# A change to a kernel

A Trainium2 kernel in Tile. Each change is traced through the code before it is run; then its result is given, and at the end why.

## The inputs

From the reference program:

~~~python
D_MODEL = 1024
BATCH = 1
SEQ = 1024
DEPTH = 1
MEM_LEN = 256
FOX_HEADS = 8
FOX_HEAD_DIM = 64
DSA_HEADS = 8
DSA_HEAD_DIM = 64
IDX_HEADS = 8
IDX_DIM = 64
MEM_HEADS = 4
MEM_HEAD_DIM = 128
BRANCH_WIDTH = 512
N_BRANCHES = 3
D_FF = 2816
ROPE_THETA = 10000.0
Q_BLOCK = 128
TOPK_MAX = 256
EPS = 1e-6
SPLIT_SIZES = (
    BRANCH_WIDTH, BRANCH_WIDTH, BRANCH_WIDTH,
    FOX_HEADS,
    BRANCH_WIDTH, DSA_HEAD_DIM, DSA_HEAD_DIM,
    IDX_HEADS * IDX_DIM, IDX_DIM, IDX_HEADS,
    BRANCH_WIDTH,
    N_BRANCHES * D_MODEL,
)
SPLIT_POINTS = tuple(int(v) for v in np.cumsum(SPLIT_SIZES)[:-1])
D_IN = int(sum(SPLIT_SIZES))
kernel_name = "hybrid_fox_dsa_mem_macaron"
_drawn_inputs = setup_inputs
def setup_inputs(seed: int = 0) -> dict:
    key = jax.random.key(seed)
    ks = jax.random.split(key, 24)
    f32 = jnp.float32
    def w(k, shape, fan_in):
        return jax.random.normal(k, shape, f32) * fan_in ** -0.5
    def gain(k, shape):
        return 1.0 + 0.02 * jax.random.normal(k, shape, f32)
    L = DEPTH
    return {
        "x": jax.random.normal(ks[0], (BATCH, SEQ, D_MODEL), f32),
        "mem": jax.random.normal(ks[1], (BATCH, MEM_LEN, D_MODEL), f32),
        "positions": jnp.broadcast_to(jnp.arange(SEQ, dtype=jnp.int32), (BATCH, SEQ)),
        "ffn1_norm": gain(ks[2], (L, D_MODEL)),
        "ffn1_w_gate": w(ks[3], (L, D_MODEL, D_FF), D_MODEL),
        "ffn1_w_up": w(ks[4], (L, D_MODEL, D_FF), D_MODEL),
        "ffn1_w_down": w(ks[5], (L, D_FF, D_MODEL), D_FF),
        "mix_norm": gain(ks[6], (L, D_MODEL)),
        "mem_norm": gain(ks[7], (L, D_MODEL)),
        "w_in": w(ks[8], (L, D_MODEL, D_IN), D_MODEL),
        "b_forget": 3.0 + 0.5 * jax.random.normal(ks[9], (L, FOX_HEADS), f32),
        "fox_q_norm": gain(ks[10], (L, FOX_HEAD_DIM)),
        "fox_k_norm": gain(ks[11], (L, FOX_HEAD_DIM)),
        "dsa_q_norm": gain(ks[12], (L, DSA_HEAD_DIM)),
        "dsa_k_norm": gain(ks[13], (L, DSA_HEAD_DIM)),
        "mem_q_norm": gain(ks[14], (L, MEM_HEAD_DIM)),
        "mem_k_norm": gain(ks[15], (L, MEM_HEAD_DIM)),
        "w_mem_kv": w(ks[16], (L, D_MODEL, 2 * BRANCH_WIDTH), D_MODEL),
        "w_branch": w(ks[17], (L, N_BRANCHES, BRANCH_WIDTH, D_MODEL), BRANCH_WIDTH),
        "w_out": w(ks[18], (L, D_MODEL, D_MODEL), D_MODEL),
        "ffn2_norm": gain(ks[19], (L, D_MODEL)),
        "ffn2_w_gate": w(ks[20], (L, D_MODEL, D_FF), D_MODEL),
        "ffn2_w_up": w(ks[21], (L, D_MODEL, D_FF), D_MODEL),
        "ffn2_w_down": w(ks[22], (L, D_FF, D_MODEL), D_FF),
    }
def setup_inputs(seed=0):
    import zlib
    import numpy as np
    out = dict(_drawn_inputs(seed))
    spreads = {}
    factors = {'ffn1_norm': 5.7,
     'mix_norm': 6.339,
     'mem_norm': 8.0,
     'fox_q_norm': 8.0,
     'fox_k_norm': 8.0,
     'dsa_q_norm': 8.0,
     'dsa_k_norm': 8.0,
     'mem_q_norm': 8.0,
     'mem_k_norm': 8.0,
     'ffn2_norm': 7.286}
    for name, (base, spread) in spreads.items():
        noise = np.random.default_rng([zlib.crc32(name.encode()), seed]).standard_normal(out[name].shape)
        drawn = base * np.exp(spread * noise) if base else spread * noise
        out[name] = __import__('jax').numpy.asarray(drawn.astype(out[name].dtype))
    for name, factor in factors.items():
        out[name] = (out[name] * factor).astype(out[name].dtype)
    return out
~~~

## The kernel

This version passes the check below. Parts that the changes do not touch are left out, as marked.

~~~python
import math
import numpy as np
import concourse.bass as bass
import concourse.tile as tile
from concourse import mybir
from concourse.masks import make_causal_mask, make_identity
F32 = mybir.dt.float32
F32R = mybir.dt.float32r
BF16 = mybir.dt.bfloat16
I32 = mybir.dt.int32
AF = mybir.ActivationFunctionType
OP = mybir.AluOpType
# ... lines 13 to 15 left out
P = 128
S = 1024
D = 1024
NT = S // P
# ... lines 20 to 25 left out
TAKEN = -3e38
C_FQ, C_FK, C_FV, C_FF = 0, 512, 1024, 1536
C_DQ, C_DK, C_IQ, C_IK, C_MQ, C_G = 1544, 2056, 2184, 2696, 2768, 3280
class _Engine:
# ... lines 30 to 41 left out
    def _cost(self, op, n, a, k):
        if self._n == "PE":
# ... lines 44 to 56 left out
class _Chain:
    def __init__(self, gen, deps=(), start=0.0):
        self.gen, self.deps, self.t, self.done, self.gate, self.n = gen, list(deps), start, False, None, 0
class _Flow:
    LAT, SAME = 0.2, 0.13
    def __init__(self, nc):
        self.clk = {"PE": 0.0, "ACT": 0.0, "DVE": 0.0}
        self.t = self.dma = self.margin = 0.0
        self.T = _Engine(self, nc.tensor, "PE")
        self.A = _Engine(self, nc.scalar, "ACT")
        self.V = _Engine(self, nc.vector, "DVE")
        self.last = None
    def charge(self, eng, cost):
        wait = self.LAT if self.last != eng else 0.0 if eng == "PE" else self.SAME
        start = max(self.clk[eng], self.t + wait)
        self.clk[eng] = self.t = start + cost
        self.last = eng
    def sync(self):
        self.t = self.clk["PE"]
    def arrival(self):
        self.dma = max(self.dma, self.clk["PE"]) + 1.5
        return self.dma + 4.0
    def _step(self, c):
        self.t, self.last = max(c.t, *(d.t for d in c.deps)) if c.deps else c.t, None
        try:
# ... lines 82 to 86 left out
            c.t = self.t + self.margin if r is None else r
        except StopIteration:
            c.t, c.done = self.t, True
    def run(self, chains, width=3, filler=None, background=None, slack=0.0, pace=None, margin=0.0):
        self.margin = margin
        chains = list(chains)
        now = self.clk["PE"]
        for c in chains:
            c.t = max(c.t, now)
        while chains:
            chains = [c for c in chains if not c.done]
            if not chains:
                break
            if background is not None and not background.done and background.t <= self.clk["PE"]:
                self._step(background)
                continue
            ready = [c for c in chains[:width] if all(d.done for d in c.deps) and (c.gate is None or c.gate())]
            when = lambda c: max([c.t] + [d.t for d in c.deps])
            pick = next((c for c in ready if when(c) <= self.clk["PE"] + slack), None)
            if pick is None and filler is not None and not filler.done and (pace is None or pace()):
                filler.t = max(filler.t, 0.0)
                if filler.t <= self.clk["PE"] + slack:
                    pick = filler
            if pick is None:
                others = [c for c in (filler, background) if c is not None and not c.done]
                if ready:
                    pick = min(ready, key=when)
                elif others:
                    pick = min(others, key=when)
                else:
                    raise RuntimeError("chains wait for one another")
            self._step(pick)
        self.sync()
LAG = 1
PACE, RESERVE = 4, 4
def trunk_layer_kernel(
    tc, x, mem, positions, ffn1_norm, ffn1_w_gate, ffn1_w_up, ffn1_w_down, mix_norm, mem_norm,
    w_in, b_forget, fox_q_norm, fox_k_norm, dsa_q_norm, dsa_k_norm, mem_q_norm, mem_k_norm,
    w_mem_kv, w_branch, w_out, ffn2_norm, ffn2_w_gate, ffn2_w_up, ffn2_w_down, out, dbg=None,
    phases=None,
):
    nc = tc.nc
    fl = _Flow(nc)
    T, A, V = fl.T, fl.A, fl.V
    chain = _Chain
    x, mem, out = x[0], mem[0], out[0]
    w_in, w_mem_kv, w_branch, w_out = w_in[0], w_mem_kv[0], w_branch[0], w_out[0]
    def plain(ap):
        return ap.bitcast(F32) if ap.dtype == F32R else ap
    def load(o, i):
        nc.sync.dma_start(plain(o), plain(i))
    def store(o, i):
        nc.sync.dma_start(plain(o), plain(i))
    def pool(name, bufs=1, **kw):
# ... lines 141 to 144 left out
    wp = pool("wp")
    ps = pool("ps", space=PSUM)
    ident = const.tile([P, P], F32, name="ident")
    make_identity(nc, ident)
    identb = const.tile([P, P], BF16, name="identb")
    nc.vector.tensor_copy(identb, ident)
    trif = const.tile([P, P], F32, name="trif")
    make_causal_mask(nc, trif, -BIG)
    trib = const.tile([P, P], BF16, name="trib")
    nc.vector.tensor_copy(trib, trif)
    banks = {"pool": ps, "single": 4}
    def bank(name="bank"):
        return banks["pool"].tile([P, 512], F32, tag="a", name=name, bufs=banks["single"])
# ... lines 158 to 162 left out
    def split(high, low, v):
        A.copy(high, v)
        V.tensor_sub(low, v, high.bitcast(F32))
    def weights(src, shape, pool_=None, tag="w", bufs=3, factor=None):
        pool_ = pool_ or wp
        keep = fl.t, fl.last
        st = wp.tile(shape, F32, tag="wS", name="wS", bufs=2)
        for d, s in src if isinstance(src, list) else [(st, src)]:
            load(st[d] if isinstance(src, list) else d, s)
        wh = pool_.tile(shape, F32R, tag=tag + "H", name="wH", bufs=bufs)
        wl = pool_.tile(shape, F32R, tag=tag + "L", name="wL", bufs=bufs)
        if factor is not None:
            V.tensor_mul(st, st, factor)
        split(wh, wl, st)
        fl.t, fl.last = keep
        return wh, wl
    def rsqrt_mean(tp, v, n):
        shape = list(v.shape)
        V.tensor_scalar(v, v, 1.0 / n, EPS, op0=OP.mult, op1=OP.add)
        y = tp.tile(shape, F32, tag="rs_y", name="rs_y", bufs=3)
        a = tp.tile(shape, F32, tag="rs_a", name="rs_a", bufs=3)
        V.tensor_scalar(y.bitcast(I32), v.bitcast(I32), -0.5, 1597466476.0, op0=OP.mult, op1=OP.add)
# ... lines 185 to 187 left out
        V.scalar_tensor_tensor(a, a, k1 / k2 ** 0.5, a, op0=OP.add, op1=OP.mult)
        V.scalar_tensor_tensor(y, a, k0, y, op0=OP.add, op1=OP.mult)
        V.tensor_mul(a, y, y)
        V.scalar_tensor_tensor(a, a, -0.5, v, op0=OP.mult, op1=OP.mult)
        V.scalar_tensor_tensor(y, a, 1.5, y, op0=OP.add, op1=OP.mult)
# ... lines 193 to 197 left out
    def norm_rows(tp, row, gain, uh, ul, t):
        sq = tp.tile([P, D], F32, tag="nsq", name="nsq", bufs=2)
        v = tp.tile([P, 1], F32, tag="nv", name="nv", bufs=3)
        A.activation(sq, row, AF.Square, accum_out=v)
# ... lines 202 to 204 left out
        for c in range(2):
            pt = bank("nT")
            for k in range(4):
                T.transpose(pt[:, k * P:(k + 1) * P], sq[:, (4 * c + k) * P:(4 * c + k + 1) * P], ident)
            keep = fl.t
            hs = uh[:, 4 * c:4 * c + 4, t * P:(t + 1) * P]
            ls = ul[:, 4 * c:4 * c + 4, t * P:(t + 1) * P]
            split(hs, ls, pt.rearrange("p (k t) -> p k t", k=4))
            if c == 0:
                fl.t = keep
    def mm3(pt, terms, first, last):
        n = len(terms)
        for i, (a, b) in enumerate(terms):
            T.matmul(pt, a, b, start=first and i == 0, stop=last and i == n - 1)
    class Block:
        def __init__(self, bp, srcs, ncols, bufs=5, tag="b", out=None):
            self.bp, self.srcs, self.ncols, self.bufs, self.tag, self.out = bp, srcs, ncols, bufs, tag, out
            self.ws, self.ready = [None] * len(srcs), [0.0] * len(srcs)
        def fetch(self, n=None):
            kper = 1024 // self.ncols
            for j in range(len(self.srcs) if n is None else min(n, len(self.srcs))):
                if self.ws[j] is None:
                    self.ws[j] = weights(self.srcs[j], [P, kper, self.ncols], self.bp, self.tag, self.bufs)
                    self.ready[j] = fl.arrival()
        def step(self, uh, ul, t, consume, after=None):
            self.fetch()
            if fl.clk["PE"] < self.ready[0]:
                yield self.ready[0]
            if after is not None:
                after.fetch(self.bufs - len(self.srcs))
            pt = self.out(t) if self.out else bank("tm")
            kper = 1024 // self.ncols
            for k in range(NK):
# ... lines 238 to 240 left out
                mm3(pt[:, :self.ncols], [(a, wh), (a, wl), (b, wh)], k == 0, k == NK - 1)
                if after is not None and k % kper == kper - 1:
                    after.fetch(self.bufs - len(self.srcs) + k // kper + 1)
            yield from consume(t, pt)
    def col_srcs(w, c0, ncols):
        kper = 1024 // ncols
        return [
            w[i * kper * P:(i + 1) * kper * P, c0:c0 + ncols].rearrange("(k p) f -> p k f", p=P)
            for i in range(NK // kper)
        ]
    def block_chains(blocks, uh, ul, nt, deps=None):
        cs = []
        for i, (b, consume) in enumerate(blocks):
            nxt = blocks[i + 1][0] if i + 1 < len(blocks) else None
            for t in range(getattr(consume, "first", 0), nt):
                cs.append(chain(b.step(uh, ul, t, consume, nxt if t == nt - 1 else None),
                                deps[t] if deps and i == 0 else getattr(consume, "deps", ())))
        return cs
    class FeedForward:
        def __init__(self, tp, uh, ul, h, w_gate, w_up, w_down):
            self.tp, self.uh, self.ul, self.h = tp, uh, ul, h
            self.w = (w_gate[0], w_up[0], w_down[0])
            self.got = {}
        def fetch(self, kind, f):
            if (kind, f) not in self.got:
# ... lines 266 to 269 left out
                self.got[kind, f] = r
            return self.got[kind, f]
        def mms(self, i, f, pt, cs):
            wh, wl = self.fetch(i, f)
            for k in range(NK):
                for n, (w, u) in enumerate(((wh, self.uh), (wh, self.ul), (wl, self.uh))):
                    for c in cs:
                        T.matmul(pt[:, c * 512:(c + 1) * 512], w[:, k], u[:, k, c * 512:(c + 1) * 512],
                                 start=k == 0 and n == 0, stop=k == NK - 1 and n == 2)
        def act(self, pts, c, hh, hl):
            sl = slice(c * 512, (c + 1) * 512)
            s = self.tp.tile([P, 512], F32, tag="silu", name="silu", bufs=2)
            A.activation(s, pts[0][:, sl], AF.Silu)
            V.tensor_mul(s, s, pts[1][:, sl])
            split(hh[:, sl], hl[:, sl], s)
        def hid_tiles(self):
            return [self.tp.tile([P, S], F32R, tag=n, name=n, bufs=3) for n in ("hh", "hl")]
# ... lines 287 to 315 left out
        def middle(self):
# ... lines 317 to 319 left out
            for f in range(1, NF):
                def ahead(f=f):
# ... lines 322 to 334 left out
        def last(self, t, then):
# ... lines 336 to 342 left out
    dq_s = scratch("dq_s", [2, 8, 64, S])
# ... lines 344 to 353 left out
    o_s = scratch("o_s", [3, 4, P, S])
    r_s = scratch("r_s", [3, 8, NT, P])
    vB_s = scratch("vB_s", [P, NT, P])
    mask_s = dram.tile([NT, P, S], BF16, name="mask_s")
    def head_norm(tp, pt, nh, bufs=4):
# ... lines 359 to 369 left out
    def turn(tp, xn, scale=None):
        pt = bank("turn")
        for j in range(4):
            T.transpose(pt[:, j * P:(j + 1) * P], xn[:, j * P:(j + 1) * P], ident)
# ... lines 374 to 376 left out
        if scale is None:
            split(thf, tlf, pt)
        else:
            A.activation(thf, pt, AF.Identity, scale=scale)
            V.scalar_tensor_tensor(tlf, pt, scale, thf.bitcast(F32), op0=OP.mult, op1=OP.subtract)
        return th, tl
    def store_pairs(dst, t, parts):
        for i, th in enumerate(parts):
            store(dst[i].rearrange("(a b) d t -> (b d) a t", b=2)[:, :, t * P:(t + 1) * P], th)
    def mem_keys(tp):
        def consume(t, pt):
            xn = head_norm(tp, pt, 4, 2)
            yield
            for i, v in enumerate(turn(tp, xn)):
                store(km_s[:, :, i].rearrange("h p m -> p h m")[:, :, t * P:(t + 1) * P], v)
        return consume
    def mem_values(tp):
        def consume(t, pt):
            th = tp.tile([P, 4, P], F32R, tag="th", name="th", bufs=2)
            tl = tp.tile([P, 4, P], F32R, tag="tl", name="tl", bufs=2)
            split(th, tl, pt.rearrange("p (h d) -> p h d", h=4))
            for i, v in enumerate((th, tl)):
                store(vm_s[:, :, i, t].rearrange("h p d -> p h d"), v)
            yield
        return consume
    def rope_tables(tmp, pi, cs, sn, ang, k, r):
# ... lines 403 to 411 left out
        c1 = 6.28125
        c2 = float(np.float32(round((2 * math.pi - c1) * 2**20) / 2**20))
        c3 = float(2 * math.pi - c1 - c2)
        magic = 12582912.0
        for dst, shift in ((sn, 0.0), (cs, 0.25)):
            yield
            V.tensor_scalar(k, ang, 1.0 / (2 * math.pi), shift, op0=OP.mult, op1=OP.add)
            V.tensor_scalar(k, k, magic, magic, op0=OP.add, op1=OP.subtract)
            V.scalar_tensor_tensor(r, k, -c1, ang, op0=OP.mult, op1=OP.add)
            V.scalar_tensor_tensor(r, k, -c2, r, op0=OP.mult, op1=OP.add)
            V.scalar_tensor_tensor(r, k, -c3, r, op0=OP.mult, op1=OP.add)
# ... lines 423 to 425 left out
            A.activation(dst, r, AF.Sin)
# ... lines 427 to 433 left out
    def rotate(tp, o, xv, cv, sv0, sv1, n, op1=OP.add):
        t2 = tp.tile([P, n, 2, 32], F32, tag="hx", name="rot2", bufs=4)
        V.tensor_tensor(o, xv, cv, op=OP.mult)
        V.tensor_tensor(t2[:, :, 0], xv[:, :, 1], sv0, op=OP.mult)
        V.tensor_tensor(t2[:, :, 1], xv[:, :, 0], sv1, op=OP.mult)
        if op1 == OP.add:
# ... lines 440 to 443 left out
    def log_sigmoid(z, parts):
        a, e, s2, q = parts
        V.scalar_tensor_tensor(a, z, -1.0, z, op0=OP.mult, op1=OP.max)
        A.activation(e, a, AF.Exp, scale=-1.0)
# ... lines 448 to 452 left out
        for d in (15, 13, 11, 9, 7, 5, 3):
            V.scalar_tensor_tensor(q, q, 1.0 / d, s2, op0=OP.add, op1=OP.mult)
        V.scalar_tensor_tensor(q, q, 1.0, a, op0=OP.add, op1=OP.mult)
        V.tensor_scalar_min(e, z, 0.0)
        V.scalar_tensor_tensor(q, q, -2.0, e, op0=OP.mult, op1=OP.add)
        return q
    class Gates:
        def __init__(self, uh, ul):
            self.u, self.got, self.tp = (uh, ul), {}, None
        def fetch(self, d):
            if d < 24 and d not in self.got:
                c0 = C_G + d * P
                self.got[d] = weights(w_in[:, c0:c0 + P].rearrange("(k p) f -> p k f", p=P), [P, NK, P])
        def work(self):
# ... lines 467 to 469 left out
            for d in range(24):
                self.fetch(d + 2)
                wh, wl = self.got.pop(d)
                for c in range(2):
                    sl = slice(c * 512, (c + 1) * 512)
                    pt = bank("gate")
                    for k in range(NK):
                        if k == NK // 2:
                            yield
                        mm3(pt, [(wh[:, k], uh[:, k, sl]), (wh[:, k], ul[:, k, sl]), (wl[:, k], uh[:, k, sl])],
                            k == 0, k == NK - 1)
                    keep = fl.t
                    sg = self.tp.tile([P, 512], F32, tag="sg", name="sg", bufs=2)
                    A.activation(sg, pt, AF.Tanh, scale=0.5)
                    store(g_s[d][:, sl], sg)
                    yield keep
    def select(sp, t):
        n = (t + 1) * P
        wk = sp.tile([P, S], F32, tag="work", name="wk", bufs=3)[:, :n]
# ... lines 489 to 491 left out
        junk = sp.tile([P, S], BF16, tag="junk", name="junk", bufs=1)[:, :n]
        m, k, fm, nf = [sp.tile([P, 1], I32, tag=nm, name=nm, bufs=3) for nm in ("sm", "sk", "sf", "sn")]
        cnt = sp.tile([P, 1], F32, tag="scnt", name="scnt", bufs=3)
        V.memset(m, 0)
        thr = 511.0 - n
        A.activation(junk, wk, AF.Sign, accum_out=cnt)
        V.tensor_scalar(k, cnt, thr, -1.0, op0=OP.is_ge, op1=OP.mult)
        V.tensor_scalar(fm, k, 0x7FFFFFFF, None, op0=OP.bitwise_xor)
        for b in range(30, -1, -1):
            V.scalar_tensor_tensor(nf, m, 1 << b, fm, op0=OP.bitwise_or, op1=OP.bitwise_xor)
            yield
            A.activation(junk, wk, AF.Sign, bias=nf.bitcast(F32)[:, 0:1], accum_out=cnt)
            V.tensor_scalar(k, cnt, thr, float(1 << b), op0=OP.is_ge, op1=OP.mult)
            V.tensor_tensor(m, m, k, op=OP.bitwise_or)
        V.tensor_tensor(nf, m, fm, op=OP.bitwise_xor)
        V.tensor_scalar(nf, nf, -2147483648, None, op0=OP.bitwise_xor)
        lo = nf.bitcast(F32)
        y = sp.tile([P, S], BF16, tag="sy", name="sy", bufs=1)[:, :n]
        q = sp.tile([P, S], BF16, tag="sq", name="sq", bufs=1)[:, :n]
        c2 = sp.tile([P, 4], F32, tag="sc2", name="sc2", bufs=2)
        V.tensor_scalar(y, wk, lo[:, 0:1], 0.0, op0=OP.is_gt, op1=OP.add, accum_out=c2[:, 0:1])
        yield
        V.tensor_scalar(y, wk, lo[:, 0:1], 3e38, op0=OP.is_le, op1=OP.mult)
        V.tensor_tensor_reduce(out=q, in0=y, in1=wk, scale=1.0, scalar=3e38, op0=OP.add, op1=OP.min,
                               accum_out=c2[:, 1:2])
        yield
        V.tensor_scalar(c2[:, 0:1], c2[:, 0:1], 255.5, None, op0=OP.is_gt)
        V.copy_predicated(lo, c2[:, 0:1].bitcast(I32), c2[:, 1:2])
        V.tensor_scalar(y, wk, lo[:, 0:1], 0.0, op0=OP.is_gt, op1=OP.add, accum_out=c2[:, 2:3])
        V.tensor_scalar(c2[:, 3:4], c2[:, 2:3], -1.0, 256.0, op0=OP.mult, op1=OP.add)
        yield
        V.tensor_scalar(q, wk, lo[:, 0:1], None, op0=OP.is_equal)
        yield
        one = sp.tile([P, 1], F32, tag="one", name="one", bufs=1)
        V.memset(one, 1.0)
        V.tensor_tensor_scan(wk, one.to_broadcast([P, n]), q, 0.0, OP.mult, OP.add)
        yield
        V.scalar_tensor_tensor(q, wk, c2[:, 3:4], q, op0=OP.is_le, op1=OP.mult)
        V.tensor_tensor(y, y, q, op=OP.add)
        mk = sp.tile([P, S], BF16, tag="mk", name="mk", bufs=1)[:, :n]
        V.tensor_scalar(mk, y, 1.0, BIG, op0=OP.subtract, op1=OP.mult)
        store(mask_s[t][:, :n], mk)
        yield
    def store_sums(tp, sums, dst):
        V.reciprocal(sums, sums)
        yield
        rt = bank("rT")
        T.transpose(rt[0:8, 0:P], sums, ident)
# ... lines 540 to 622 stand in the diff
    def load_k(tp, parts):
        ks = []
        for i in range(2):
            t = tp.tile([P, S], F32R, tag=f"ks{i}", name=f"ks{i}", bufs=2)
            for b in range(2):
                load(t[b * 64:(b + 1) * 64], parts[i])
            ks.append(t)
        return ks
    def load_v(tp, src):
        t = tp.tile([P, NT, P], F32R, tag="vs", name="vs", bufs=2)
        load(t, src)
        return t
    def fox_head(tp, h):
        cb = tp.tile([P, S], F32, tag="cb", name="cb", bufs=2)
        def operands():
            r = (load_q(tp, fq_s, h), *load_k(tp, (fk_s[0, h], fk_s[1, h])), load_v(tp, fv_s[h]))
            load(cb, c_s[h].partition_broadcast(P))
# ... lines 640 to 647 stand in the diff
        ql = tp.tile([P, S], F32R, tag="vs", name="vs", bufs=2)
        km = tp.tile([P, 2, MEM], F32R, tag="ks0", name="km", bufs=2)
        vm = tp.tile([P, 2, 2, P], F32R, tag="ks1", name="vm", bufs=2)
        load(qh, mq_s[0, h])
        load(ql, mq_s[1, h])
        load(km, km_s[h])
        load(vm, vm_s[h])
        sums = tp.tile([P, NT], F32, tag="sums", name="sums", bufs=3)
        fl.t = max(fl.t, fl.clk["PE"]) + 4.0
        yield
        for cp in range(2):
            po = None
            for ch in (2 * cp, 2 * cp + 1):
                prs = []
                sp = bank("spm")
                for t in (2 * ch, 2 * ch + 1):
                    sl = slice(t * P, (t + 1) * P)
                    mm3(sp[:, (t % 2) * MEM:(t % 2 + 1) * MEM],
                        [(qh[:, sl], km[:, 0]), (qh[:, sl], km[:, 1]), (ql[:, sl], km[:, 0])], True, True)
                ns = tp.tile([P, S], F32, tag="ns", name="ns", bufs=4)
                nmx = tp.tile([P, 2], F32, tag="nmx", name="nmx", bufs=4)
                V.reduce_max(nmx, sp.rearrange("p (a m) -> p a m", a=2), axis=AX.X)
                V.tensor_scalar_mul(nmx, nmx, -scale)
                for i in range(2):
                    A.activation(ns[:, i * MEM:(i + 1) * MEM], sp[:, i * MEM:(i + 1) * MEM], AF.Exp,
                                 bias=nmx[:, i:i + 1], scale=scale, accum_out=sums[:, 2 * ch + i:2 * ch + i + 1])
                yield
                pt = bank("pT")
                for kb in range(2):
                    for i in range(2):
                        T.transpose(pt[:, (2 * kb + i) * P:(2 * kb + i + 1) * P],
                                    ns[:, i * MEM + kb * P:i * MEM + (kb + 1) * P], ident)
                ph = tp.tile([P, 512], F32R, tag="ph", name="ph", bufs=3)
                pl = tp.tile([P, 512], F32R, tag="pl", name="pl", bufs=3)
                split(ph, pl, pt)
                yield
                if po is None:
                    po = bank("po")
                o0 = (ch - 2 * cp) * 256
                for kb in range(2):
                    va, vb = vm[:, 0, kb], vm[:, 1, kb]
                    ks = slice(kb * 256, (kb + 1) * 256)
                    mm3(po[:, o0:o0 + 256], [(va, ph[:, ks]), (va, pl[:, ks]), (vb, ph[:, ks])], kb == 0, kb == 1)
            os = tp.tile([P, 512], F32, tag="os", name="os", bufs=2)
            A.copy(os, po)
            store(o_s[2, h][:, cp * 512:(cp + 1) * 512], os)
        yield from store_sums(tp, sums, r_s[2, h])
    def branch(tp, n, os_, first, dst):
        got = {}
        def fetch(dp):
            if dp < 4 and dp not in got:
                got[dp] = weights(w_branch[n][:, dp * 256:(dp + 1) * 256].rearrange("(k p) f -> p k f", p=P), [P, 4, 256])
        fetch(0)
        fetch(1)
        for dp in range(4):
            fetch(dp + 2)
            wh, wl = got.pop(dp)
            for c in range(2):
                for d in (2 * dp, 2 * dp + 1):
# ... lines 707 to 713 left out
                    pt = bank("br")
                    for k in range(4):
                        oh, ol = os_[k]
                        mm3(pt, [(wh[:, k, ds_], oh[:, sl]), (wh[:, k, ds_], ol[:, sl]), (wl[:, k, ds_], oh[:, sl])],
                            k == 0, k == 3)
                    keep = fl.t
                    V.scalar_tensor_tensor(g, g, 1.0, pt, op0=OP.add, op1=OP.mult)
                    if not first:
                        V.tensor_add(g, g, m)
                    if dst is None:
                        store(mg_s[d][:, sl], g)
                    else:
                        hv, lv = dst[0][:, d, sl], dst[1][:, d, sl]
                        A.activation(hv, g, AF.Identity, scale=0.5)
                        V.scalar_tensor_tensor(lv, g, 0.5, hv.bitcast(F32), op0=OP.mult, op1=OP.subtract)
                    yield keep
    def o_loaded(op, n, k):
        f = op.tile([P, S], F32, tag="oR", name="oR", bufs=2)
        w = 2 if n < 2 else 1
        for b in range(w):
            load(f[b * P // w:(b + 1) * P // w],
                 r_s[n, w * k + b].rearrange("t q -> (t q)").partition_broadcast(P // w))
        return weights(o_s[n, k], [P, S], op, "o", 8, f)
    up = pool("u", side="right")
    uh = up.tile([P, NK, S], F32R, name="uh")
    ul = up.tile([P, NK, S], F32R, name="ul")
# ... lines 740 to 746 left out
    rows = [h[:, NT - 2 + t] for t in range(2)]
    for t in range(2):
        load(rows[t], mem[t * P:(t + 1) * P, :])
    load(mgain, mem_norm[0].partition_broadcast(P))
    gain = gain_row(nmp, ffn1_norm)
    for t in range(NT - 2):
        load(h[:, t], x[t * P:(t + 1) * P, :])
    blocks = [(Block(mkp, col_srcs(w_mem_kv, 0, 512), 512, 4), mem_keys(mkp)),
              (Block(mkp, col_srcs(w_mem_kv, 512, 512), 512, 4), mem_values(mkp))]
    mnorm = [chain(norm_rows(nmp, rows[t], mgain, mh, ml, t)) for t in range(2)]
    def x_norm(t):
        if t >= NT - 2:
            load(h[:, t], x[t * P:(t + 1) * P, :])
        yield from norm_rows(nmp, h[:, t], gain, uh, ul, t)
    xnorm = [chain(x_norm(t), [mnorm[t - NT + 2]] if t >= NT - 2 else ()) for t in range(NT)]
    kv = block_chains(blocks, mh, ml, 2, [[c] for c in mnorm])
    fl.run(mnorm + xnorm[:2] + kv[:1] + xnorm[2:4] + kv[1:2] + xnorm[4:5] + kv[2:3] + xnorm[5:6] + kv[3:] + xnorm[6:],
           width=3)
    mkp.release()
    nmp.release()
    tp = pool("ffn1")
    ff = FeedForward(tp, uh, ul, h, ffn1_w_gate, ffn1_w_up, ffn1_w_down)
    fl.run([chain(ff.first())])
    gfx, gfk, gmx, gmk = [vec.tile([P, 1], F32, name=n) for n in ("gfx", "gfk", "gmx", "gmk")]
    for dst, src in ((gfx, fox_q_norm), (gfk, fox_k_norm)):
        for b in range(2):
            load(dst[b * 64:(b + 1) * 64], src[0].unsqueeze(1))
    load(gmx, mem_q_norm[0].unsqueeze(1))
    load(gmk, mem_k_norm[0].unsqueeze(1))
    V.tensor_mul(gmx, gmx, gmk)
    V.tensor_mul(gfx, gfx, gfk)
    bf = vec.tile([P, 8], F32, name="bf")
    load(bf, b_forget[0].partition_broadcast(P))
    g_dq, g_dk = [vec.tile([P, 64], F32, name=n) for n in ("g_dq", "g_dk")]
# ... lines 781 to 786 left out
    def narrow_srcs():
        r = []
        for i in range(2):
            rws = w_in[i * 512:(i + 1) * 512]
            r.append([((slice(None), slice(None), slice(d0, d0 + n)),
                       rws[:, c0:c0 + n].rearrange("(k p) f -> p k f", p=P))
                      for d0, c0, n in ((0, C_DK, 128), (128, C_IK, 120), (248, C_FF, 8))])
        return r
    nps = []
    def narrow_out(t):
        while len(nps) < 2:
            nps.append(banks2("nar"))
# ... lines 799 to 802 left out
    def to_mix(t):
        store(h_s[t], h[:, t])
        yield from norm_rows(tp, h[:, t], gain2, uh, ul, t)
# ... lines 806 to 809 left out
    lastc = [chain(ff.last(t, to_mix)) for t in range(NT)]
    nch = block_chains([(nb, narrow)], uh, ul, NT, [[c] for c in lastc])
    order = lastc[:3]
    for t in range(NT):
        order += [nch[t]] + lastc[t + 3:t + 4]
    fl.run(order, width=4)
# ... lines 816 to 820 left out
    tp = pool("proj")
    tmp = pool("narrow")
    gates.tp = sgp
    gates_f = chain(gates.work())
# ... lines 825 to 827 left out
    ikk = [tp.tile([P, S], F32R, name=f"ikk{i}") for i in range(2)]
    mk_block = lambda c0: Block(blk, col_srcs(w_in, c0, 512), 512)
    mq_block = mk_block(C_MQ)
    mq_block.fetch()
    def prepare():
        ab = [sel.tile([P, 4, 256], F32, tag="work", name="ab", bufs=3) for _ in range(2)]
        for i in range(2):
            A.copy(ab[i].rearrange("p t c -> p (t c)"), nps[i])
# ... lines 836 to 838 left out
        for i in range(2):
            ts = slice(4 * i, 4 * i + 4)
            split(vB[:, ts, 0:64], vB[:, ts, 64:128], ab[i][:, :, 64:128])
            V.tensor_scalar_mul(iw[:, ts], ab[i][:, :, 192:200], 8.0 ** -0.5 * 64.0 ** -0.5)
            V.tensor_tensor(z[:, ts], ab[i][:, :, 248:256], bf.unsqueeze(1).to_broadcast([P, 4, 8]), op=OP.add)
        store(vB_s, vB)
# ... lines 845 to 847 left out
        yield from rope_tables(tmp, pos_i, cs, sn, a2[:, 0], a2[:, 1], r2)
# ... lines 849 to 856 left out
        for i in range(2):
# ... lines 858 to 861 left out
            A.activation(sq3[:, ts], ab[i][:, :, 0:64], AF.Square)
        yield
        v = tp.tile([P, NT], F32, tag="hv", name="hv", bufs=3)
        V.reduce_sum(v, sq3, axis=AX.X)
# ... lines 866 to 872 left out
        for c in range(2):
            yield
            parts = turn(tp, kk[:, 4 * c:4 * c + 4].rearrange("p t a d -> p (t a d)"))
            sl = slice(c * 512, (c + 1) * 512)
            for i, w in enumerate(parts):
                w2 = w.rearrange("p a t -> p (a t)")
                store(dk_s[i][:, sl], w2[64:128])
                for b in range(2):
                    store(ikk[i][b * 64:(b + 1) * 64, sl], w2[0:64])
# ... lines 882 to 888 left out
        for t in range(NT):
            T.transpose(lt[0:8, t * P:(t + 1) * P], lf[:, t], ident)
        lrow = tp.tile([8, S], F32, tag="iqs", name="lrow", bufs=2)
        crow = tp.tile([8, S], F32, tag="iqs", name="crow", bufs=2)
        one = sel.tile([P, 1], F32, tag="one", name="one", bufs=1)
        V.memset(one, 1.0)
        A.copy(lrow, lt[0:8])
        V.tensor_tensor_scan(crow, one[0:8].to_broadcast([8, S]), lrow, 0.0, OP.mult, OP.add)
        V.tensor_scalar_mul(crow, crow, -8.0)
        store(c_s, crow)
        tmp.release()
    prep = chain(prepare())
    sel_ready = []
    def index_queries(t, pt):
        o = tp.tile([P, 512], F32, tag="hx", name="hxn", bufs=4)
        cb = cs[:, t].unsqueeze(1).unsqueeze(1).to_broadcast([P, 8, 2, 32])
        sb = sn[:, t].unsqueeze(1).to_broadcast([P, 8, 32])
        rotate(tp, o.rearrange("p (h a d) -> p h a d", h=8, a=2), pt.rearrange("p (h a d) -> p h a d", h=8, a=2),
               cb, sb, sb, 8, OP.subtract)
# ... lines 908 to 916 left out
        acc = sel.tile([P, S], F32, tag="work", name="acc", bufs=3)
        start = fl.t
        for h_ in range(8):
            fl.t = max(start, fl.clk["PE"])
            pt2 = banks2("isc")
            for c0 in range(0, n, 512):
                c1 = min(n, c0 + 512)
                mm3(pt2[:, c0:c1], [(stk[:, h_], ikk[0][:, c0:c1]), (stk[:, h_], ikk[1][:, c0:c1])], True, True)
            A.activation(pt2[:, :n], pt2[:, :n], AF.Relu)
# ... lines 926 to 928 left out
            else:
                V.scalar_tensor_tensor(acc[:, :n], pt2[:, :n], iw[:, t, h_:h_ + 1], acc[:, :n], op0=OP.mult, op1=OP.add)
            yield ready
        V.tensor_tensor(acc[:, n - P:n], acc[:, n - P:n], trib, op=OP.add)
        store(sc_s[t][:, :n], acc[:, :n])
        sel_ready.append(t)
    def selection():
        active, nxt = [], 2
        while active or nxt < NT:
            while len(active) < 2 and nxt < NT and nxt in sel_ready:
                active.append(chain(select(sel, nxt), start=fl.clk["PE"]))
                nxt += 1
            if not active:
                yield fl.clk["PE"] + 5.0
# ... lines 943 to 945 left out
            active = [c for c in active if not c.done]
            yield min([c.t for c in active], default=fl.clk["PE"])
    index_queries.first, index_queries.deps = 2, [prep]
    sel_c = chain(selection())
    def normed(dst, nh, scale):
        def consume(t, pt):
            xn = head_norm(tp, pt, nh)
            yield
            parts = turn(tp, xn, scale)
            if nh == 8:
                store_pairs(dst, t, parts)
            else:
                for i, w in enumerate(parts):
                    store(dst[i].rearrange("h d t -> d h t")[:, :, t * P:(t + 1) * P], w)
        return consume
    def sparse_queries(t, pt):
        xn = head_norm(tp, pt, 8)
        o = tp.tile([P, 512], F32, tag="hx", name="hsq", bufs=4)
        bc = lambda a, s: a.unsqueeze(1).to_broadcast(s)
        rotate(tp, o.rearrange("p (h a d) -> p h a d", h=8, a=2), xn.rearrange("p (h a d) -> p h a d", h=8, a=2),
               bc(cgq[:, t], [P, 8, 2, 32]), bc(sgq[:, t, 0], [P, 8, 32]), bc(sgq[:, t, 1], [P, 8, 32]), 8)
        yield
        store_pairs(dq_s, t, turn(tp, o))
    def fox_values(t, pt):
        vt = tp.tile([P, 8, P], F32R, tag="iqs", name="iqs", bufs=2)
        split(vt[:, :, 0:64], vt[:, :, 64:128], pt.rearrange("p (h d) -> p h d", h=8))
        store(fv_s.rearrange("h p t d -> p h t d")[:, :, t], vt)
        return
        yield
    blocks = [(mq_block, normed(mq_s, 4, gmx[:, 0:1])), (mk_block(C_IQ), index_queries),
              (mk_block(C_FK), normed(fk_s, 8, None)), (mk_block(C_FQ), normed(fq_s, 8, gfx[:, 0:1])),
              (mk_block(C_FV), fox_values), (mk_block(C_DQ), sparse_queries)]
    chains = block_chains(blocks, uh, ul, NT)
    fl.run(chains[:2] + [prep] + chains[2:], width=5, filler=gates_f, background=sel_c, margin=1.0)
    tp.release()
    blk.release()
    while gates_f.n % 2:
        fl._step(gates_f)
    repartition(8)
    tp = pool("att")
    masks = []
    right = {"up": up}
    def finish(c):
        keep, keep_clk = (fl.t, fl.last), dict(fl.clk)
        while not c.done:
            fl._step(c)
        (fl.t, fl.last), fl.clk = keep, keep_clk
    def fill():
        yield from gates_f.gen
        finish(sel_c)
# ... lines 996 to 999 left out
        os_ = []
        for k in range(4):
            os_.append(o_loaded(op, 2, k))
            yield fl.clk["PE"] + 2.0
        yield from branch(op, 2, os_, True, None)
        os_ = []
        for k in range(4):
            while not foxes[2 * k + 1].done:
                yield fl.clk["PE"] + 1.0
            os_.append(o_loaded(op, 0, k))
            yield fl.clk["PE"] + 2.0
        for t in branch(op, 0, os_, False, None):
            if len(b_os) < 4 and sparses[2 * len(b_os) + 1].done:
                b_os.append(o_loaded(op, 1, len(b_os)))
            yield t
    shared, b_os = [], []
    def sparse_operands():
        for t in range(NT):
            masks.append(tp.tile([P, (t + 1) * P], BF16, name=f"mask{t}"))
            if t < 2:
                if t:
                    V.memset(masks[t][:, :P], 0.0)
                V.tensor_copy(masks[t][:, t * P:], trib)
            else:
                load(masks[t], mask_s[t][:, :(t + 1) * P])
        shared.extend((*load_k(tp, (dk_s[0], dk_s[1])), load_v(tp, vB_s)))
    def sparse_chain(i):
        if i == 0:
            finish(sel_c)
            sparse_operands()
        else:
            yield lambda: len(shared) > 0
        yield from sparse_head(tp, shared, masks, i)
    mems = [chain(mem_head(tp, i)) for i in range(4)]
    foxes = [chain(fox_head(tp, i)) for i in range(8)]
    sparses = [chain(sparse_chain(i)) for i in range(8)]
    fill_c = chain(fill())
    heads = mems + foxes + sparses
    left = 2 * 24 * 2 - gates_f.n + 40
# ... lines 1039 to 1045 stand in the diff
    uh = up.tile([P, NK, S], F32R, name="uh2")
    ul = up.tile([P, NK, S], F32R, name="ul2")
    tp = pool("merge")
    def last_branch():
# ... lines 1050 to 1055 stand in the diff
        fl._step(fill_c)
    tp.release()
    op.release()
    repartition(4)
    hp = pool("h2", side="right")
    h = hp.tile([P, NT, D], F32, name="h2")
    for t in range(NT):
        load(h[:, t], h_s[t])
    tp = pool("norm3")
    gain3 = gain_row(tp, ffn2_norm)
    blk = pool("blk2")
    def residual(half):
        def consume(t, pt):
            hv = h[:, t, half * 512:(half + 1) * 512]
            V.tensor_add(hv, hv, pt)
            if half:
                yield from norm_rows(tp, h[:, t], gain3, uh, ul, t)
        return consume
    blocks = [(Block(blk, col_srcs(w_out, i * 512, 512), 512), residual(i)) for i in range(2)]
    fl.run(block_chains(blocks, uh, ul, NT), width=4)
    blk.release()
    tp.release()
    tp = pool("ffn2")
    ff = FeedForward(tp, uh, ul, h, ffn2_w_gate, ffn2_w_up, ffn2_w_down)
    fl.run([chain(ff.first())])
    ff.middle()
    def to_out(t):
        store(out[t * P:(t + 1) * P, :], h[:, t])
        return
        yield
    fl.run([chain(ff.last(t, to_out)) for t in range(NT)])
# ... lines 1087 to 1097 left out
def kernel(**inputs):
    import concourse.bacc as bacc
    from concourse.bass_utils import run_bass_kernel_spmd
    nc = bacc.Bacc("TRN2", target_bir_lowering=False, num_devices=1)
    arrays, args = {}, []
    for name in _INS:
        a = np.ascontiguousarray(inputs[name])
        arrays["in_" + name] = a
        args.append(nc.dram_tensor("in_" + name, a.shape, mybir.dt.from_np(a.dtype), kind="ExternalInput").ap())
    args.append(nc.dram_tensor("out_0", (1, S, D), F32, kind="ExternalOutput").ap())
# ... lines 1108 to 1111 left out
~~~

## The check

Each version is built for the chip and then run in the instruction-level simulator with its race detector on. The run must end, and the outputs must be finite and agree with the reference within bounds. A version can fail by a data race, a semaphore race, a deadlock, NaN or inf, wrong values, a read of memory that it has not written, or a refusal by the build. The simulator fills memory that was never written with NaN and refuses most reads of bytes that still belong to an earlier tile. Tile gives a tile its slot at its first write; tiles of one tag take their slots in the order in which the code first writes them, while other ready work may be reordered; a deadlock over slots is found when the kernel is built. The race detector takes semaphore waits and drains, with what follows from them, as order. Queue order serves between TensorE's matmuls and transposes, except in the row-tile case below; on another engine it does not order a compute instruction's write after an earlier compute instruction's read, whatever the distance. It also counts as data races, when nothing orders them, two engines on one PSUM bank and 32-partition quadrant, reads included; two matmuls from different row tiles of one tiling mode into one bank and quadrant; and two Pool instructions in which different Q7 cores both read or both write the same 16 partitions, the cores being counted from each operand's start partition. A wait on an engine's compute instruction covers its earlier compute instructions. Most reads of SBUF or PSUM bytes last written under another tensor's name are refused, padding included.

## Change 1, to the kernel above

~~~diff
--- before.py
+++ after.py
@@ -540,83 +540,92 @@
         rs = tp.tile([8, P], F32, tag="rs", name="rs", bufs=2)
         V.tensor_copy(rs, rt[0:8, 0:P])
         store(dst, rs)
-    def head64(tp, operands, bias, tri, dst, rdst):
+    def head64(tp, operands, bias, tri, dst, rdst, tags=None):
         qs, kh, kl, v = operands()
         sums = tp.tile([P, NT], F32, tag="sums", name="sums", bufs=3)
         fl.t = max(fl.t, fl.clk["PE"]) + 4.0
         yield
-        for cp in range(2):
-            po = None
-            for ch in (2 * cp, 2 * cp + 1):
-                prs = []
-                for t in (2 * ch, 2 * ch + 1):
-                    n = (t + 1) * P
-                    q = qs[:, t * P:(t + 1) * P]
-                    ns = tp.tile([P, S], F32, tag="ns", name="ns", bufs=4)[:, :n]
-                    nmx = tp.tile([P, 2], F32, tag="nmx", name="nmx", bufs=4)
-                    parts = []
-                    for c0 in range(0, n, 512):
-                        c1 = min(n, c0 + 512)
-                        diag = tri and c1 == n
-                        sp = bank("sp")[:, :c1 - c0]
-                        mm3(sp, [(q, kh[:, c0:c1]), (q, kl[:, c0:c1])], True, not diag)
-                        if diag:
-                            T.matmul(sp[:, -P:], identb, trib, start=False, stop=True)
-                        parts.append((c0, c1, sp))
-                    keep = fl.t
-                    best = 3e38
-                    for i, (c0, c1, sp) in enumerate(parts):
-                        V.tensor_tensor_reduce(
-                            out=ns[:, c0:c1], in0=sp, in1=bias(t)[:, c0:c1], scale=-0.125, scalar=best,
-                            op0=OP.add, op1=OP.min, accum_out=nmx[:, i:i + 1],
-                        )
-                        best = nmx[:, i:i + 1]
-                    A.activation(ns, ns, AF.Exp, bias=best, scale=-1.0, accum_out=sums[:, t:t + 1])
-                    prs.append(ns)
-                    if t % 2 == 0:
-                        fl.t = keep
+        def scores(ch):
+            prs = []
+            for t in (2 * ch, 2 * ch + 1):
+                n = (t + 1) * P
+                q = qs[:, t * P:(t + 1) * P]
+                tag, bufs = ("ns", 4) if tags is None or ch % 2 == 0 else (tags[t % 2], 2)
+                ns = tp.tile([P, S], F32, tag=tag, name="ns", bufs=bufs)[:, :n]
+                nmx = tp.tile([P, 2], F32, tag="nmx", name="nmx", bufs=4)
+                parts = []
+                for c0 in range(0, n, 512):
+                    c1 = min(n, c0 + 512)
+                    diag = tri and c1 == n
+                    sp = bank("sp")[:, :c1 - c0]
+                    mm3(sp, [(q, kh[:, c0:c1]), (q, kl[:, c0:c1])], True, not diag)
+                    if diag:
+                        T.matmul(sp[:, -P:], identb, trib, start=False, stop=True)
+                    parts.append((c0, c1, sp))
+                keep = fl.t
+                best = 3e38
+                for i, (c0, c1, sp) in enumerate(parts):
+                    V.tensor_tensor_reduce(
+                        out=ns[:, c0:c1], in0=sp, in1=bias(t)[:, c0:c1], scale=-0.125, scalar=best,
+                        op0=OP.add, op1=OP.min, accum_out=nmx[:, i:i + 1],
+                    )
+                    best = nmx[:, i:i + 1]
+                A.activation(ns, ns, AF.Exp, bias=best, scale=-1.0, accum_out=sums[:, t:t + 1])
+                prs.append((ns, fl.t))
+                if t % 2 == 0:
+                    fl.t = keep
+            return prs
+        po, prs = None, scores(0)
+        for ch in range(4):
+            if tags is not None and ch < 3:
+                fl.t = max(prs[0][1] - 2.5, fl.clk["PE"] - 1.0)
                 yield
-                if po is None:
-                    po = bank("po")
-                o0 = (ch - 2 * cp) * 256
-                def pv(i, w, ph, pl):
-                    last = i == ch
-                    for j, pp in enumerate((ph, pl)):
-                        T.matmul(po[:, o0:o0 + 256], v[:, 2 * i], pp[:, 0:256], start=i == 0 and j == 0, stop=False)
-                        q0 = P if last else 0
-                        T.matmul(po[:, o0 + q0:o0 + 256], v[:, 2 * i + 1], pp[:, 256:w],
-                                 start=False, stop=last and j == 1)
-                wait = []
-                for i in range(ch + 1):
-                    w = 384 if i == ch else 512
-                    pt = bank("pT")
-                    T.transpose(pt[:, 0:P], prs[0][:, 2 * i * P:(2 * i + 1) * P], ident)
-                    T.transpose(pt[:, P:2 * P], prs[1][:, 2 * i * P:(2 * i + 1) * P], ident)
-                    if i < ch:
-                        T.transpose(pt[:, 2 * P:3 * P], prs[0][:, (2 * i + 1) * P:(2 * i + 2) * P], ident)
-                    T.transpose(pt[:, w - P:w], prs[1][:, (2 * i + 1) * P:(2 * i + 2) * P], ident)
-                    keep = fl.t
-                    ph = tp.tile([P, 512], F32R, tag="ph", name="ph", bufs=3)
-                    pl = tp.tile([P, 512], F32R, tag="pl", name="pl", bufs=3)
-                    split(ph[:, :w], pl[:, :w], pt[:, :w])
-                    wait.append((fl.t, i, w, ph, pl))
-                    if len(wait) > LAG:
-                        fl.t = wait[0][0]
-                        pv(*wait.pop(0)[1:])
-                    fl.t = max(keep, wait[0][0]) if len(wait) >= LAG else keep
-                    yield
-                while wait:
+                ahead = scores(ch + 1)
+            fl.t = prs[1][1]
+            yield
+            if po is None:
+                po = bank("po")
+            o0 = (ch % 2) * 256
+            def pv(i, w, ph, pl):
+                last = i == ch
+                for j, pp in enumerate((ph, pl)):
+                    T.matmul(po[:, o0:o0 + 256], v[:, 2 * i], pp[:, 0:256], start=i == 0 and j == 0, stop=False)
+                    q0 = P if last else 0
+                    T.matmul(po[:, o0 + q0:o0 + 256], v[:, 2 * i + 1], pp[:, 256:w],
+                             start=False, stop=last and j == 1)
+            wait = []
+            for i in range(ch + 1):
+                w = 384 if i == ch else 512
+                pt = bank("pT")
+                p0, p1 = prs[0][0], prs[1][0]
+                T.transpose(pt[:, 0:P], p0[:, 2 * i * P:(2 * i + 1) * P], ident)
+                T.transpose(pt[:, P:2 * P], p1[:, 2 * i * P:(2 * i + 1) * P], ident)
+                if i < ch:
+                    T.transpose(pt[:, 2 * P:3 * P], p0[:, (2 * i + 1) * P:(2 * i + 2) * P], ident)
+                T.transpose(pt[:, w - P:w], p1[:, (2 * i + 1) * P:(2 * i + 2) * P], ident)
+                keep = fl.t
+                ph = tp.tile([P, 512], F32R, tag="ph", name="ph", bufs=3)
+                pl = tp.tile([P, 512], F32R, tag="pl", name="pl", bufs=3)
+                split(ph[:, :w], pl[:, :w], pt[:, :w])
+                wait.append((fl.t, i, w, ph, pl))
+                if len(wait) > 1:
                     fl.t = wait[0][0]
-                    yield
                     pv(*wait.pop(0)[1:])
-            lo = tp.tile([P, 512], F32, tag="lo", name="lo", bufs=1)
-            os = tp.tile([P, 512], F32, tag="os", name="os", bufs=2)
-            A.copy(lo[0:64], po[64:128])
-            V.tensor_add(os[0:64], po[0:64], lo[0:64])
-            store(dst[:, cp * 512:(cp + 1) * 512], os[0:64])
+                fl.t = max(keep, wait[0][0])
+                yield
+            pv(*wait.pop(0)[1:])
+            if ch % 2:
+                lo = tp.tile([P, 512], F32, tag="lo", name="lo", bufs=1)
+                os = tp.tile([P, 512], F32, tag="os", name="os", bufs=2)
+                A.copy(lo[0:64], po[64:128])
+                V.tensor_add(os[0:64], po[0:64], lo[0:64])
+                store(dst[:, (ch // 2) * 512:(ch // 2 + 1) * 512], os[0:64])
+                po = None
+            if ch < 3:
+                prs = ahead if tags is not None else scores(ch + 1)
         yield from store_sums(tp, sums, rdst)
-    def load_q(tp, src, h):
-        t = tp.tile([P, S], F32R, tag="qs", name="qs", bufs=2)
+    def load_q(tp, src, h, tag="qs"):
+        t = tp.tile([P, S], F32R, tag=tag, name="qs", bufs=2)
         for i in range(2):
             load(t[i * 64:(i + 1) * 64], src[i, h])
         return t
@@ -640,8 +649,9 @@
             return r
         yield from head64(tp, operands, lambda t: cb, True, o_s[0, h // 2][(h % 2) * 64:(h % 2 + 1) * 64], r_s[0, h])
     def sparse_head(tp, kv, masks, h):
-        yield from head64(tp, lambda: (load_q(tp, dq_s, h), *kv), lambda t: masks[t], False,
-                          o_s[1, h // 2][(h % 2) * 64:(h % 2 + 1) * 64], r_s[1, h])
+        yield from head64(tp, lambda: (load_q(tp, dq_s, h, ("qs", "qs", "cb")[h % 3]), *kv), lambda t: masks[t], False,
+                          o_s[1, h // 2][(h % 2) * 64:(h % 2 + 1) * 64], r_s[1, h],
+                          (("ks0", "ks1"), ("vs", "cb"))[h % 2])
     def mem_head(tp, h):
         scale = 128.0 ** -0.5
         qh = tp.tile([P, S], F32R, tag="qs", name="qs", bufs=2)
@@ -1039,7 +1049,7 @@
     total = 4 * 8 + 16 * 15
     def pace():
         return fill_c.n <= min(left * (sum(c.n for c in heads) / total) + PACE, left - RESERVE)
-    fl.run(heads, width=2, filler=fill_c, background=sel_c, pace=pace)
+    fl.run(heads, width=3, filler=fill_c, background=sel_c, pace=pace)
     op = right["op"]
     tp.release()
     up = pool("u2")
@@ -1050,6 +1060,7 @@
         while len(b_os) < 4:
             b_os.append(o_loaded(op, 1, len(b_os)))
         yield fl.clk["PE"] + 8.0
+        yield lambda: fill_c.done
         yield from branch(tp, 1, b_os, False, (uh, ul))
     fl.run([chain(last_branch())], filler=fill_c)
     while not fill_c.done:
~~~

### Trace

1. The diff, hunk by hunk.
- `head64`: gains `tags`; scores move into `scores(ch)`; one loop over `ch` 0..3. With `tags`, `ahead = scores(ch + 1)` is traced before the transposes of `ch`, and for odd `ch` the `ns` tiles go to `tags[t % 2]` with bufs 2. The trailing `pv` loses its yield. Tags touched: ns (4), nmx (4), PSUM "a", ph/pl (3), lo (1), os (2), sums (3).
- `load_q`: the tag becomes an argument, bufs 2.
- `sparse_head`: q tag is `("qs","qs","cb")[h % 3]`; `tags` is ("ks0","ks1") for even h, ("vs","cb") for odd h.
- `fl.run(heads, width=3, ...)` replaces width 2.
- `last_branch`: a gate on `fill_c.done`.

2. Values in `head64`. `o0 = (ch % 2) * 256` gives 0, 256, 0, 256, equal to the old `(ch - 2*cp)*256`. The store at ch=1 goes to columns 0:512 and at ch=3 to 512:1024, then `po = None`. LAG was 1, so `len(wait) > 1` matches and exactly one entry remains for the final `pv`. The second `start` in `po` (ch=1, columns 256:512) comes after the group of ch=0 has issued its last matmul. The Trainium skill, PSUM — Partial Sum Buffer, states that such a start clears bits and leaves data, and that matmuls complete in program order, so columns 0:256 survive. The arithmetic is unchanged.

3. Space and bufs. All borrowed tags exist with bufs 2 and 4 KiB per partition; `[P, S]` F32 is 4096 bytes. No tag grows. Each borrowed `ns` is written by `tensor_tensor_reduce` over `[:, :n]` before Exp and the transposes read it.

4. Width 3 on two-slot tags, mem phase. Each mem head takes qs (qh), vs (ql), ks0 (km), ks1 (vm), all bufs 2, in its first step. Run `fl.run`: `chains[:3]` is mem0, mem1, mem2, with no deps and no gate, and `c.t = now`. mem0 steps, issues four loads, sets `fl.t = max(fl.t, clk PE) + 4.0` and yields. No PE work was charged, so mem1 is due and does the same; then mem2 is due and does the same. Three tiles of tag qs are first written before any reader is traced.

5. Is that alone a deadlock? The load of mem2's qh needs a slot freed by mem0's or mem1's last score matmul. Tile may move other ready work past a blocked first write, so here, beside data and slot waits, it is tag order that binds. A cycle needs a tile of mem0 and of mem1 written, in some tag's order, after tiles of mem2 that exhaust or precede it. mem2's first compute step writes `sp = bank("spm")` on tag "a". All three heads become due at now+4.0. `pick` takes the first due chain in list order, or, with none due and the filler not picked, `min(ready, key=when)`. mem0 steps: 6 matmuls, then reduce, scale and two Exp, so its `c.t` lies beyond the PE clock. mem1 is then picked and likewise ends beyond the PE clock. mem2, still at now+4.0, is picked next unless mem0 is already due again. While mem0 goes through all its 12 steps, mem0 or mem1 would have to be due at every pick to shut mem2 out, and each of their compute steps ends on ACT or DVE work after the PE clock. So mem2's `spm` tile is traced while mem0 and mem1 still have chunks to go.

6. Follow the cycle. The first write of mem2's `spm` is a matmul reading qh and km of mem2. Those loads wait for qs and ks0 slots. The slots belong to mem0 and mem1 and are released after their last readers: the ch=3 score matmuls for qh and km, the ch=3 pv matmuls for vm. Those matmuls write `bank("spm")` and `bank("po")` tiles of tag "a" that the code writes after mem2's `spm`. Tiles of one tag are first written in code order, so mem0's and mem1's later banks wait for mem2's bank, which waits for the loads, which wait for those later banks. Tags ns and nmx close the same loop. Under width 2 the third head entered only once one head was `done`, which kept two tiles per tag live.

7. Is there a line that holds mem2 back? The gate mechanism is `c.gate`, set by a yielded callable. The printed body of `mem_head` yields only bare values. Its opening lines are shown in the diff context and go straight from `scale` to the tile calls. `mems = [chain(mem_head(tp, i)) ...]` passes no deps. `fox_head` lines around its operands show no gate, and `foxes` has no deps. The lines of `_step` that handle the yield are left out; they are unchanged by the diff and no width limit per kind is printed. Nothing printed closes step 6.

8. Fox heads. Each takes qs, ks0, ks1, vs, cb, all bufs 2, held until its ch=3 matmuls. Three in flight repeat the cycle of step 6 through "a", ns and nmx.

9. Sparse heads. `sparse_operands` loads the shared keys into ks0 and ks1 and the shared values into vs; each holds one of two slots until head 7 ends. One slot of each remains. Even heads 0 and 2 are in flight together and both want ks0 and ks1 for ch=1, later ch=3. Head 2's ch=1 tile waits for head 0's transposes of ch=1; these can be traced after head 2's `sp` banks, which stay held until the blocked reduce runs, so a cycle here depends on the trace order. For qs: heads 0, 1 use qs, head 2 uses cb, head 3 takes qs once one head is done, which need not be head 0 or 1. For cb: head 2's q and head 1's `ns` fill both slots, and head 3's `ns` makes a possible third. These come after the mem phase.

10. The new gate. `yield lambda: fill_c.done` leaves `ready` empty, so the filler is stepped until done, and the gate opens. It orders the trace of the last branch after the fill; no hang arises in the tracer.

11. Weighing. Values, operands and space close in steps 2 and 3; Tile places the semaphores. The three-wide run over tags with two slots gives a slot cycle already among mem0, mem1 and mem2, which follows from the printed scheduling rules, with further ones among the fox heads and possible ones among the sparse heads. A deadlock over slots is found at build. The forecast is a deadlock.

Verdict before the run: it deadlocks (chance of passing: 7 in 100).

### Result

The version deadlocked.

~~~text
DeadlockException: Deadlock detected!
Tile wH_9119 (needed by I-9121, InstTensorCopy from kernel.py::40) is waiting for a slot of tag 'wH' (without tag= or offset=, a tile's tag is its name) of pool 'wp' (bufs=3); all of that tag's slots are held by wH_6708, wH_8722, wH_8917.
Tile qs_8824 (needed by I-8828, InstDMACopy from kernel.py::137) is waiting for a slot of tag 'qs' (without tag= or offset=, a tile's tag is its name) of pool 'att' (bufs=2); all of that tag's slots are held by qs_8806, qs_8815.
Tile vs_8825 (needed by I-8829, InstDMACopy from kernel.py::137) is waiting for a slot of tag 'vs' (without tag= or offset=, a tile's tag is its name) of pool 'att' (bufs=2); all of that tag's slots are held by vs_8807, vs_8816.
Tile km_8826 (needed by I-8830, InstDMACopy from kernel.py::137) is waiting for a slot of tag 'ks0' of pool 'att' (bufs=2); all of that tag's slots are held by km_8808, km_8817.
Tile vm_8827 (needed by I-8831, InstDMACopy from kernel.py::137) is waiting for a slot of tag 'ks1' of pool 'att' (bufs=2); all of that tag's slots are held by vm_8809, vm_8818.
Tile wS_9633 (needed by I-9634, InstDMACopy from kernel.py::137) is waiting for a slot of tag 'wS' (without tag= or offset=, a tile's tag is its name) of pool 'wp' (bufs=2); all of that tag's slots are held by wS_9117, wS_9434.
Tile cb_10147 (needed by I-10159, InstDMACopy from kernel.py::137) is waiting for a slot of tag 'cb' (without tag= or offset=, a tile's tag is its name) of pool 'att' (bufs=2); all of that tag's slots are held by cb_9531, cb_9619.
If the tiles on a line above must be live at the same time, raise bufs= for their tag or give some of them another tag.
  line 1119, in kernel: with tile.TileContext(nc) as tc:
~~~

## Trying a fix

Steps 4 to 6 found this fault. The message's `qs_8824`, `vs_8825`, `km_8826` and `vm_8827` are the third mem head's operands; `qs_8806`, `qs_8815`, `km_8808` and `km_8817` are among the two earlier heads' tiles. `width=3` must stop reaching mem and fox heads, and steps 8 and 9's sparse cases need bounds.

~~~diff
--- before.py
+++ after.py
@@ -1015,10 +1015,10 @@
         os_ = []
         for k in range(4):
-            while not foxes[2 * k + 1].done:
+            while not all(c.done for c in foxes[:2 * k + 2]):
                 yield fl.clk["PE"] + 1.0
             os_.append(o_loaded(op, 0, k))
             yield fl.clk["PE"] + 2.0
         for t in branch(op, 0, os_, False, None):
-            if len(b_os) < 4 and sparses[2 * len(b_os) + 1].done:
+            if len(b_os) < 4 and all(c.done for c in sparses[:2 * len(b_os) + 2]):
                 b_os.append(o_loaded(op, 1, len(b_os)))
             yield t
@@ -1039,6 +1039,9 @@
             sparse_operands()
         else:
-            yield lambda: len(shared) > 0
-        yield from sparse_head(tp, shared, masks, i)
+            yield lambda: len(shared) > 0 and all(c.done for c in sparses[:max(i - 2, 0)])
+        body = sparse_head(tp, shared, masks, i)
+        yield next(body)
+        yield lambda: all(c.done for c in sparses[:max(i - 1, 0)])
+        yield from body
     mems = [chain(mem_head(tp, i)) for i in range(4)]
     foxes = [chain(fox_head(tp, i)) for i in range(8)]
@@ -1050,5 +1053,6 @@
     def pace():
         return fill_c.n <= min(left * (sum(c.n for c in heads) / total) + PACE, left - RESERVE)
-    fl.run(heads, width=3, filler=fill_c, background=sel_c, pace=pace)
+    fl.run(mems + foxes, width=2, filler=fill_c, background=sel_c, pace=pace)
+    fl.run(sparses, width=3, filler=fill_c, background=sel_c, pace=pace)
     op = right["op"]
     tp.release()
~~~

Mem and fox heads again keep two operand tiles per tag. Three consecutive sparse heads may hold queries, two in `qs` and one in `cb`; only the oldest two compute, so at most four `ns`, three `ph` and one borrowed tile beside each shared one are live. The `done` tests also cover both heads of a pair. A second gate in one chain rests on left-out lines of `_step`, and the filler must still reach `right["op"]`. A pass is likely. Chance of passing: 80 in 100.

The patched version passed the check.

The run confirms the patched version in the simulator; it was not run on a chip. It cures the fault. It adds a little more trace order than needed: no sparse head is traced before the last step of the last fox head. It gives up three mem or fox heads in flight and three computing sparse heads. The phrase "steps 8 and 9's sparse cases" above is inexact: step 8 treats fox heads. The second gate rested on left-out lines of `_step`. The two `done` tests were not tested alone.

## Why change 1 failed

Heads in flight may not outnumber the slots of a tag that each holds until late in its work, when the heads that hold the slots still have to write tiles that come, in the order of some other tag, after a tile of the blocked head. The rule comes from the code and the message, together with code order within a tag. The message does not name the closing edge; tag "a" is the likely one. The original `width=2` protected these lines.

On a chip. The build stops while the instructions are being ordered, so no program exists and nothing reaches a chip.

The trace in hindsight. Steps 4 to 6 decided it. Step 5 is false in "all its 12 steps": `mem_head` yields 1 + 4×2 + 1 = 10 times, so it has 11 steps; the argument stands. Step 6's edge through tag "a" stays likely. Steps 7 and 10 rested on left-out lines of `_step`. The cb line fits step 8 but does not confirm it: the fox heads' `qs` tiles come after the blocked `qs_8824` in tag order, so their `cb` slots stay held because of the mem heads' deadlock alone. `width=2` for mem and fox heads rules out the case of step 8 as well. Step 8 is inexact for cb: its last reader is the ch=3 `tensor_tensor_reduce`, not a matmul. Step 9's borrowed tags stay in the patched version, which passes with at most two sparse heads computing; their cycle with three computing was not shown.

To carry over. When a change raises the number of interleaved chains in a Tile kernel, list the tags that each chain holds from its first step to its last and compare their `bufs` with the new width, in functions that the diff leaves untouched as well.
